# A change to a kernel

A Trainium2 kernel in raw Bass. Each change is traced through the code before it is run; then its result is given, and at the end why.

## The inputs

From the reference program:

~~~python
D_MODEL = 2048
BATCH = 1
SEQ = 256
DEPTH = 1
CHUNK = 64
HG_HEADS = 8
HG_DK = 128
HG_DV = 128
HG_WIDTH = HG_HEADS * HG_DV
AT_HEADS = 16
AT_DH = 64
AT_WIDTH = AT_HEADS * AT_DH
LEFT_CHUNKS = 8
BAND = (LEFT_CHUNKS + 1) * CHUNK
REL_CLIP = 256
N_REL = 2 * REL_CLIP + 1
D_FF = 4 * D_MODEL
N_BRANCH = 2
EPS = 1e-6
D_IN = 4 * HG_WIDTH + 3 * AT_WIDTH + N_BRANCH * D_MODEL
SPLIT_POINTS = (HG_WIDTH, 2 * HG_WIDTH, 3 * HG_WIDTH, 4 * HG_WIDTH,
                4 * HG_WIDTH + AT_WIDTH, 4 * HG_WIDTH + 2 * AT_WIDTH, 4 * HG_WIDTH + 3 * AT_WIDTH)
GRID_W = 64
GM_GROUPS = 8
GM_HEAD = 128
GM_WIDTH = GM_GROUPS * GM_HEAD
CHUNK_2 = 128
NA_HEADS = 16
NA_HEAD_DIM = 64
NA_WIDTH = NA_HEADS * NA_HEAD_DIM
NA_KR = 8
NA_KC = 16
IN_COLS = 2 * GM_WIDTH + 3 * NA_WIDTH + N_BRANCH * D_MODEL
D_FF_2 = 5504
CONV_W = 3
RMS_EPS = 1e-6
LN_EPS = 1e-5
NEG_INF = -1e30
_drawn_inputs = setup_inputs
def setup_inputs(seed=0):
    out = dict(first_inputs(seed))
    for name, value in second_inputs(seed + 1).items():
        if name != "x":
            out[name + "_2"] = value
    return out
def setup_inputs(seed=0):
    import zlib
    import numpy as np
    out = dict(_drawn_inputs(seed))
    spreads = {}
    factors = {'hg_norm_w': 6.794,
     'rel_bias': 5.947,
     'norm_mix_w': 4.459,
     'gm_ln_b_2': 8.0,
     'conv_b_2': 8.0,
     'norm_mlp_w': 8.0}
    for name, (base, spread) in spreads.items():
        noise = np.random.default_rng([zlib.crc32(name.encode()), seed]).standard_normal(out[name].shape)
        drawn = base * np.exp(spread * noise) if base else spread * noise
        out[name] = __import__('jax').numpy.asarray(drawn.astype(out[name].dtype))
    for name, factor in factors.items():
        out[name] = (out[name] * factor).astype(out[name].dtype)
    return out
~~~

## The kernel

This version passes the check below. Parts that the changes do not touch are left out, as marked.

~~~python
from contextlib import ExitStack
import concourse.bass as bass
import numpy as np
from concourse import mybir
F32 = mybir.dt.float32
F32R = mybir.dt.float32r
BF16 = mybir.dt.bfloat16
ALU = mybir.AluOpType
ACT = mybir.ActivationFunctionType
AX_X = mybir.AxisListType.X
ds = bass.ds
P = 128
T = 256
NT = T // P
# ... lines 15 to 22 left out
AT_SCALE = 64 ** -0.5
# ... lines 24 to 33 left out
KB = 8
# ... lines 35 to 39 left out
    def __init__(self, name, before, iters, blocks, tiles, crosses, shapes=None):
# ... lines 41 to 92 left out
def down_units(step):
    nk = FF2 % KB if step.group < 0 else KB
    return [(u // nk, u % nk, nk) for u in (2 * step.t, 2 * step.t + 1)]
# ... lines 96 to 107 left out
    out, before = {}, None
    for name, iters, blocks, tiles, crosses, shapes in plan:
        before = out[name] = Phase(name, before, iters, blocks, tiles, crosses, shapes)
# ... lines 111 to 121 left out
):
    ph = phases()
    last_phase = ph["ffn2last"]
    with ExitStack() as ctx:
# ... lines 126 to 136 left out
        XY = sb("XY", [P, KD, 2 * T], F32R)
        G = sb("G", [P, 2 * KD, T])
        Gf = G[:, :, :].rearrange("p a t -> p (a t)")
        U = G[:, 0:KD, :]
# ... lines 141 to 147 left out
        HS = sb("HS", [P, 4, 4, P])
# ... lines 149 to 158 left out
        probs = sb("probs", [P, NT, 2, T])
# ... lines 160 to 164 left out
        psE, psA, psT, psS, psX = (psum(n) for n in ("psE", "psA", "psT", "psS", "psX"))
# ... lines 166 to 169 left out
        mix_rs, mix_ln = small[:, 24:27], small[:, 28:31]
        tok_r1, tok_ln, tok_ms, tok_rs = (small[:, 40 + 2 * n:42 + 2 * n] for n in range(4))
        val_sum, val_mean, val_sq, val_rs = small[:, 48:52], small[:, 52:54], small[:, 54:56], small[:, 56:58]
        val_banks = [[acc[0], acc[1]], [psA, psE]]
        gain, shift = Gf[:, 0:WIDTH], Gf[:, WIDTH:2 * WIDTH]
        def head_value(kind, i):
            if i == HEADS - 1:
                return (v_nat, av_nat)[kind][:, :, :]
            return G[:, KD + 2 * i + kind, :].rearrange("p (a n) -> p a n", a=NT)
        def near_value(i):
            if i < 5:
                return G[:, (8, 9, 12, 16, 20)[i], :].rearrange("p (a n) -> p a n", a=NT)
            return (AT[:, 0:NT, :], v_nat[:, :, :], av_nat[:, :, :])[i - 5]
        def head2_bank(i, t):
            return acc[(7 * i + t) % 2]
        def values(a):
            return Gf[:, 24 * T + a * WIDTH:24 * T + (a + 1) * WIDTH]
        def wk(n):
            return work[:, n, 0:T]
        KQ = HS[:, 0, :, :].rearrange("p a t -> p (a t)")
        GT = HS[:, 1, :, :].rearrange("p a t -> p (a t)")
        def spans(n):
# ... lines 192 to 197 stand in the diff
            return x[:, T - 1:P - 1:-1]
        four_banks = [acc[0], acc[1], psT, psX]
        def ffn_bank(p, i, t):
            if p.name.startswith("ffn2"):
                return up_banks[(p.tile(i, t) - ph["ffn2first"].tbase) % 3]
            shift = -ffn_counts(p.name)[1] % 4 if p.name.endswith("first") else 0
            return four_banks[(t + shift) % 4]
        up_banks = [acc[0], acc[1], acc_first]
        down_banks = [[psT, psX], [psE, psA]]
        final_row = Gf[:, NT * D:(NT + 1) * D]
        final_last = Gf[:, (NT + 1) * D:(NT + 1) * D + NT * CHUNK]
        square_sums = small[:, 48:56]
        def token_part(a, c):
            return Gf[:, a * D + c * CHUNK:a * D + (c + 1) * CHUNK]
        def on_last_chunk(name, step):
            return name == "ffn2last" and down_units(step)[0][0] == LAST_CHUNK
        def complete(step):
            return step.kind == "up" and step.half == 1
        def gate_of(i, b):
            j, half = divmod(b, 2)
            return i * 16 + (4 * (j // 2) + 2 * half + j % 2)
        def mixed_before(b, blocks):
# ... lines 220 to 229 left out
        dve_step, act_step = sem("dve_step"), sem("act_step")
# ... lines 231 to 238 left out
        def S(name):
            if name not in names:
                names[name] = sem(name)
            return names[name]
# ... lines 243 to 245 left out
        def _(sp):
# ... lines 247 to 293 left out
            for a in range(NT):
                for c, (c0, c1) in enumerate(((0, OUT_ACT), (D - CHUNK, D))):
# ... lines 296 to 300 left out
        def _(pe):
            def products(p, i, b, bank, X, k0, first, last, nk=KB, col=0, width=P, operand=None, ks=None, used=1):
                s = p.slot(i, b)
                hi = w_hi[s][:, 0:nk * width].rearrange("p (k n) -> p k n", k=nk)
                lo = w_lo[s][:, 0:nk * width].rearrange("p (k n) -> p k n", k=nk)
                ks = range(nk) if ks is None else ks
                if col == 0 and ks[0] == 0:
                    pe.wait_ge(lo_ready, p.block(i, b) - RAW + 1)
                def high(k):
                    return nc.tensor.matmul(bank[:, :], hi[:, k, col:col + P], X[:, k0 + k, :],
                                            start=first and k == 0, stop=last and k == nk - 1 and k % 2 == 1,
                                            skip_group_check=True)
                def low(k):
                    return nc.tensor.matmul(bank[:, 0:T], lo[:, k, col:col + P], X[:, k0 + k, 0:T],
                                            start=False, stop=last and k == nk - 1 and k % 2 == 0, skip_group_check=True)
                for k in ks:
                    if operand is not None:
                        pe.wait_ge(*operand(k0 + k))
                    if k % 2 == 0:
                        high(k)
                        done = low(k)
                    else:
                        low(k)
                        done = high(k)
                if col + P == width and used:
                    done.then_inc(w_used, used)
            def value_products(p, b, X, banks, ready, turn=False):
# ... lines 328 to 332 left out
                for k in range(2):
# ... lines 334 to 336 left out
                    for a in range(NT):
# ... lines 338 to 343 left out
                        done = nc.tensor.matmul(bank[:, :], x_lo, hi[:, k, :], start=False, stop=last, skip_group_check=True)
                done.then_inc(w_used, 1)
            def raw_products(b, banks):
                pe.wait_ge(landed[b], 16)
                for k in range(2):
                    pe.wait_ge(u_ready, 2 * b + k + 1)
                    for a in range(NT):
                        done = nc.tensor.matmul(banks[a][:, :], U[:, 2 * b + k, a * P:(a + 1) * P],
                                                w_raw[b][:, k * CHUNK:(k + 1) * CHUNK],
                                                start=b + k == 0, stop=False, skip_group_check=True)
                done.then_inc(w_used, 1)
            def token_sums(n, col):
                for a in range(NT):
                    done = nc.tensor.matmul(psT[:, col + a:col + a + 1], sqacc[:, n, a * P:(a + 1) * P], ones[:, 0:1],
                                            start=True, stop=True)
                return done
# ... lines 360 to 363 left out
            def rms_sum(source=0, dst=psS):
# ... lines 365 to 392 left out
            def level_products(n):
                def job(i):
                    pe.wait_ge(S("kq_ready"), (LEVELS + 1) * i + n + 1)
                    if n >= 2:
                        pe.wait_ge(S("pairs_taken"), LEVELS * i + n - 1)
                    z, nb, bank = 1 << n, P >> (n + 1), pair_bank(n)
                    done = nc.tensor.matmul(bank[:, 0:P], HS[:, 3, 0, :], hs_view(P, [[2 * z, nb], [P + z, 2], [1, z]]), start=True, stop=True)
                    if n == 0:
                        for a in range(NT):
                            done = nc.tensor.matmul(bank[:, (a + 1) * P:(a + 2) * P], HS[:, 0, 3 * a, :], HS[:, 2, a, :],
                                                    start=True, stop=True)
                    done.then_inc(S("pairs_full"), 1)
                return job
            def tile_pairs(i):
                pe.wait_ge(S("kq_ready"), (LEVELS + 1) * i + LEVELS + 1)
                nc.tensor.matmul(psE[:, T:T + P], HS[:, 0, 0, :], HS[:, 0, 1, :], start=True, stop=True).then_inc(S("top_full"), 1)
            def scan_out(i):
                pe.wait_ge(S("pairs_taken"), LEVELS * (i + 1))
                pe.wait_ge(S("top_copied"), i + 1)
                v = head_value(0, i)
                nc.tensor.matmul(psE[:, 0:T], v[:, 0, :], AT[:, 0:2, :], start=True, stop=False, skip_group_check=True)
                nc.tensor.matmul(psE[:, P:T], v[:, 1, :], AT[:, 2, :], start=False, stop=True,
                                 skip_group_check=True).then_inc(S("o_full"), 1)
# ... lines 416 to 433 stand in the diff
                def job(i):
                    pe.wait_ge(S(f"probs_ready{x}"), i * 2 + 2)
                    for h, bank in enumerate((psT, psX)):
                        for n, (k, q) in enumerate(parts):
                            done = nc.tensor.transpose(bank[:, n * P:(n + 1) * P], probs[:, q, h, k * P:(k + 1) * P], ident[:, :])
                        done.then_inc(S(f"pT_full{x}"), 1)
                return job
            def attend(x):
                def job(i):
                    pe.wait_ge(S(f"pT_ready{x}"), i * 3 + 3)
                    av = head_value(1, i) if x == 1 else near_value(i)
                    for h in range(2):
                        nc.tensor.matmul(psS[64 * h:64 * h + 64, 0:T], av[:, 0, 64 * h:64 * h + 64],
                                         pT[:, 0:2, :] if h == 0 else wk(6), start=True, stop=False, skip_group_check=True)
                    for h in range(2):
                        dst = psS[64 * h:64 * h + 64, :]
                        if x == 1:
                            done = nc.tensor.matmul(dst[:, P:T], av[:, 1, 64 * h:64 * h + 64],
                                                    pT[:, 2, :] if h == 0 else wk(7)[:, 0:P],
                                                    start=False, stop=True, skip_group_check=True)
                        else:
                            done = nc.tensor.matmul(dst[:, 0:T], av[:, 1, 64 * h:64 * h + 64],
                                                    pT[:, 2:4, :] if h == 0 else wk(7),
                                                    start=False, stop=True, skip_group_check=True)
                    done.then_inc(S(f"attended{x}"), 1)
                return job
            after1 = {
                5: [level_products(0)],
                6: [level_products(1)],
                7: [level_products(2)],
# ... lines 464 to 471 stand in the diff
            for i in range(p.iters):
                in_tiles(p, i, XU, after1, lambda t: acc_first if t == 0 else acc[(t - 1) % 2])
            def branches(name):
                p = ph[name]
                X = XY if name == "branch1" else XU
                x = name[-1]
                for i in range(p.iters):
                    for b in range(p.blocks):
                        pe.wait_ge(acc_free, p.tile(i, b) - 3 + TILE_CREDIT)
                        if b < 2:
                            pe.wait_ge(acc_free, p.tbase - 1 + b + TILE_CREDIT)
                        if i + b == 0:
                            pe.wait_ge(S(f"ya_ready{x}"), HEADS - 1)
                            products(p, i, b, four_banks[0], X, 0, True, True, ks=range(KB - 1), used=0)
                        elif i == 0 and b == 1:
                            pe.wait_ge(S(f"yb_ready{x}"), HEADS)
                            products(p, i, b, four_banks[1], X, KB, True, True, used=0)
                            pe.wait_ge(S(f"ya_ready{x}"), HEADS)
                            products(p, i, 0, four_banks[0], X, 0, True, True, ks=(KB - 1,), used=2)
                        else:
                            products(p, i, b, four_banks[b % 4], X, KB * (b % 2), True, True)
            def out_projection(name):
# ... lines 494 to 507 left out
            def ffn(name, i, X, A, ready, operand=None, sums=0):
                p, tile, waited = ph[name], 0, set()
                for b, s in enumerate(FFN[name]):
# ... lines 511 to 520 left out
                    nk = FF2 % KB if s.group < 0 else KB
                    if s.group not in waited:
                        pe.wait_ge(ready, made(name, i, s.group) + nk)
                        waited.add(s.group)
# ... lines 525 to 531 left out
            def token_downs(p, i, b, s, A, halves, used):
# ... lines 533 to 536 left out
                for e, (c, k, nk) in enumerate(down_units(s)):
# ... lines 538 to 540 left out
                    for a in halves:
# ... lines 542 to 549 left out
                        done = nc.tensor.matmul(bank[:, :], x_lo, hi[:, e, :], start=False, stop=k == nk - 1, skip_group_check=True)
                if used:
                    done.then_inc(w_used, used)
                return done
# ... lines 554 to 559 left out
            for b in range(p.blocks):
                c = b // (KD // 2)
                if b in (KD, 3 * KD // 2):
                    pe.wait_ge(S("gv_ready"), NT * (c - 1))
                value_products(p, b, XY, val_banks[c % 2], one_by_one(x_ready, KD))
                if b == 3:
                    pe.wait_ge(sq_added, 2 * KD)
                    rms_sum()
                    pe.wait_ge(sq2_added, KD)
                    token_sums(0, 0)
                    token_sums(1, 2).then_inc(S("tok_sum"), 1)
                    rms_sum(1, psX)
            pe.wait_ge(S("ws_in"), 16)
            def mix(i):
                if i % 2:
                    return
                pe.wait_ge(S("vn_ready"), NT)
                pe.wait_ge(S("ya_z2"), i)
                for n in range(2 * NT):
                    h, a = i + n // NT, n % NT
                    done = nc.tensor.matmul(psA[:, n * P:(n + 1) * P], values(a)[:, h * P:(h + 1) * P],
                                            HS[:, 0:2, :, :].rearrange("p a b c -> p (a b c)")[:, ds(h * P, P)],
                                            start=True, stop=True)
# ... lines 583 to 590 stand in the diff
            p = ph["heads2"]
            for i in range(p.iters):
                in_tiles(p, i, XY, after2, lambda t: head2_bank(i, t))
            branches("branch2")
            out_projection("out2")
            ffn("ffn2first", 0, XU, XY, S("act2_ready"), operand=one_by_one(x_ready, 2 * KD), sums=3 * KD)
            for i in range(ph["ffn2"].iters):
                ffn("ffn2", i, XU, XY, S("act2_ready"))
            ffn("ffn2last", 0, XU, XY, S("act2_ready"))
            last = [(b, s) for b, s in enumerate(FFN["ffn2last"]) if on_last_chunk("ffn2last", s)]
            for b, s in last:
                done = token_downs(last_phase, 0, b, s, XY, (0,), 0)
            done.then_inc(S("first_half"), 1)
            for b, s in last:
                token_downs(last_phase, 0, b, s, XY, (1,), 1)
        @block.scalar
        def _(act):
            link = Link(act, act_step)
            act.dma_start(cols[:, :], columns).then_inc(v_in, 16)
            act.dma_start(ident[:, :], identity).then_inc(c_in, 16)
            act.preload_act_table_set("natural_log_exp_and_others")
            def round_block(p, i, b):
# ... lines 613 to 623 left out
            def rstd(dst, src, width, eps, tmp, done):
                link(act.activation(tmp, src, ACT.Ln, bias=eps, scale=1.0 / width))
                act.activation(dst, tmp, ACT.Exp, scale=-0.5).then_inc(done, 1)
            act.wait_ge(S("eps_set"), 4)
            for q in range(KD // 2):
                act.wait_ge(x_in[q], 16)
                act.activation(squares[:, 2 * q:2 * q + 2, :], hT[:, 2 * q:2 * q + 2, :], ACT.Square).then_inc(S("squared"), 1)
                if q % 2:
                    four = slice(2 * q - 2, 2 * q + 2)
# ... lines 633 to 638 left out
            def value_tile(c, a):
# ... lines 640 to 642 left out
                near = 4 if c < 2 else 3
                ins = act.activation(G[:, KD + 2 * h0 + kind:KD + 2 * (h0 + near - 1) + kind + 1:2, a * P:(a + 1) * P],
                                     bank[:, 0:near, :], ACT.Copy, scale=scale)
                if near == 3:
                    ins = act.activation((v_nat, av_nat)[kind][:, a, :], bank[:, 3, :], ACT.Copy, scale=scale)
                ins.then_inc(S("vals_out"), 1)
            for b in range(p.blocks):
                if b:
                    round_block(p, 0, b)
                if 4 <= b < KB:
                    four = slice(4 * b - 2 * KB, 4 * b - 2 * KB + 4)
# ... lines 654 to 660 left out
                if b == 10:
# ... lines 662 to 664 left out
                    rstd(rs[:, :], psS[:, 0:T], D, eps_rms, rs1[:, :], rs_ready)
# ... lines 666 to 690 left out
            def softmax_exp(a, nk, x, i):
                act.wait_ge(S(f"max_ready{x}"), i * 2 + a + 1)
                for h in range(2):
                    ins = act.activation(probs[:, a, h, 0:nk], probs[:, a, h, 0:nk], ACT.Exp,
                                         bias=soft[:, 1, a, h:h + 1], accum_out=soft[:, 2, a, h:h + 1])
                    ins.then_inc(S(f"exp_done{x}"), 1)
            def evac_pT(h, x, i):
# ... lines 698 to 700 left out
                    act.activation(pT[:, 0:n, :], psT[:, 0:n * P], ACT.Copy).then_inc(S(f"pT_ready{x}"), 1)
                else:
                    act.activation(wk(6), psX[:, 0:T], ACT.Copy).then_inc(S(f"pT_ready{x}"), 1)
                    act.activation(wk(7)[:, 0:(n - 2) * P], psX[:, T:n * P], ACT.Copy).then_inc(S(f"pT_ready{x}"), 1)
            def high_of_attention(x, i, X):
                act.wait_ge(S(f"attended{x}"), i + 1)
                act.activation(X[:, ds(i + HEADS, 1), 0:T], psS[:, 0:T].rearrange("p (a t) -> p a t", a=1),
                               ACT.Copy).then_inc(S(f"ybh_ready{x}"), 1)
            for i in range(p.iters):
                for b in range(p.blocks):
                    t = b // 2
                    if b == 0:
                        round_next(p, i, b)
                    if b % 2:
                        copy_cross(p, i, t, b, acc_first if t == 0 else acc[(t - 1) % 2])
                        round_next(p, i, b)
                    if b == 1:
                        sigmoid_of(0, "hf_z", "hf_sig", i)
                    if b and b % 2 == 0 and b not in (14, 16):
                        round_next(p, i, b)
                    if b == 3:
                        sigmoid_of(2, "hq_z", "hq_sig", i)
# ... lines 723 to 731 stand in the diff
                        act.activation(AT[:, 1, :], psE[:, T:T + P], ACT.Copy).then_inc(S("top_copied"), 1)
                        round_next(p, i, b)
                    if b == 16:
                        act.wait_ge(S("o_full"), i + 1)
                        act.activation(wk(0)[:, 0:P], psE[:, 0:P], ACT.Copy)
                        act.activation(wk(0)[:, P:T], turned(psE), ACT.Copy).then_inc(S("o_copied"), 1)
                        evac_pT(0, 1, i)
                        evac_pT(1, 1, i)
                        round_next(p, i, b)
                        if i == HEADS - 1:
                            act.preload_act_table_set("natural_log_exp_and_others")
                    if b == 17:
                        high_of_attention(1, i, XY)
                        act.wait_ge(S("o_sum"), i + 1)
                        link(act.activation(wk(5), psE[:, 0:T], ACT.Ln, bias=eps_rms, scale=1.0 / P))
                        act.activation(wk(5), wk(5), ACT.Exp, scale=-0.5).then_inc(S("o_rstd"), 1)
                        act.wait_ge(S("ya_z1"), i + 1)
                        act.activation(XY[:, ds(i, 1), 0:T], work[:, 0:1, 0:T], ACT.Copy).then_inc(S("yah_ready1"), 1)
            def free_cross(p, i, t):
                act.wait_ge(acc_free, p.tile(i, t) - 1 + TILE_CREDIT)
            def branches(name, X):
                p, x = ph[name], name[-1]
# ... lines 754 to 782 left out
            rstd(rs[:, :], psS[:, 0:T], D, eps_rms, rs1[:, :], rs_ready)
# ... lines 784 to 789 left out
            def ffn1(name, i):
                p, tile, c = ph[name], 0, 0
                for b, s in enumerate(FFN[name]):
# ... lines 793 to 808 left out
            def norms_one():
                act.wait_ge(stat_done, 3)
                link(act.activation(rs[:, :], psS[:, 0:T], ACT.Ln, bias=eps_rms, scale=1.0 / D))
# ... lines 812 to 822 left out
            def value_squares():
                act.wait_ge(S("tok_mean"), 3)
                for a in range(NT):
                    if a:
                        act.wait_ge(S("val_squared"), a)
                    act.activation(probs[:, :, :, :].rearrange("p a b c -> p (a b c)"), values(a), ACT.Square, bias=val_mean[:, a:a + 1],
# ... lines 829 to 846 left out
                    for a in range(NT):
                        for h in range(4):
                            ins = act.activation(near_value(4 * (c - 2) + h)[:, a, :], val_banks[c % 2][a][:, h * P:(h + 1) * P],
                                                 ACT.Copy, scale=tok_rs[:, a:a + 1])
                        ins.then_inc(S("av_out"), 1)
                if b in (7, 15):
                    act.wait_ge(S("tok_mean"), 2)
                    act.wait_ge(w_used, p.block(0, b) + 1)
                    for a in range(NT):
                        act.activation(values(a)[:, c * CHUNK:(c + 1) * CHUNK], val_banks[c][a][:, :], ACT.Gelu_apprx_tanh,
                                       scale=tok_rs[:, a:a + 1], accum_out=val_sum[:, 2 * c + a:2 * c + a + 1]).then_inc(S("gv_ready"), 1)
            p = ph["heads2"]
            round_block(p, 0, 0)
            for i in range(p.iters):
                for b in range(p.blocks):
                    t = b // 2
                    if b % 2:
                        copy_cross(p, i, t, b, head2_bank(i, t))
                    round_next(p, i, b)
                    if b == 1:
                        act.wait_ge(S("u_z"), i + 1)
                        act.activation(wk(0), wk(0), ACT.Gelu_apprx_tanh).then_inc(S("u_ready"), 1)
# ... lines 869 to 877 stand in the diff
                    if b == 12:
                        evac_pT(1, 2, i)
                    if b == 13:
                        high_of_attention(2, i, XU)
            branches("branch2", XY)
            out_projection("out2", XU, 2, C_FFN2)
            act.wait_ge(stat_done, 5)
            rstd(rs[:, :], psS[:, 0:T], D, eps_rms, rs1[:, :], rs_ready)
            def final_squares(c, halves):
                g = chunk_number("ffn2last", 0, FF2 // KB - 1, c)
                for a in halves:
                    act.wait_ge(S("chunk_out"), NT * g + a + 1)
                    if NT * c + a >= 2:
                        act.wait_ge(S("sqf_added"), NT * c + a - 1)
                    act.activation(probs[:, a, :, :].rearrange("p b c -> p (b c)"), token_part(a, c), ACT.Square,
                                   accum_out=square_sums[:, 4 * a + c:4 * a + c + 1]).then_inc(S("sqf_added"), 1)
            def conv_late(u, n):
                if u is None:
                    return
                if u.value == 0:
                    act.wait_ge(S("gate_conv"), n + 1)
                    act.activation(wk(4), wk(2), ACT.Silu).then_inc(S("gate_silu"), 1)
# ... lines 900 to 902 left out
            def ffn2(name, i, late):
                p, tile, c = ph[name], 0, 0
                for b, s in enumerate(FFN[name]):
# ... lines 906 to 941 left out
        def _(pool):
            def add_square(n):
                pool.wait_ge(sq_ready, n + 1)
                nc.gpsimd.tensor_tensor(sqacc[:, 0, :], sqacc[:, 0, :], sqb[:, 0, :], ALU.add).then_inc(sq_added, 1)
# ... lines 946 to 964 left out
            for b in range(p.blocks):
                add_square(KD + b)
                pool.wait_ge(sq2_ready, b + 1)
                nc.gpsimd.tensor_tensor(sqacc[:, 1, :], sqacc[:, 1, :], sqb[:, 1, :], ALU.add).then_inc(sq2_added, 1)
# ... lines 969 to 973 left out
        def _(dve):
# ... lines 975 to 987 left out
            def tile_sum(p, i, c, b, t, bank, dst):
                dve.wait_ge(cross_ready, p.cross(i, c) + 1)
                mark(V.tensor_tensor(dst, bank[:, 0:T], cross[:, p.cross(i, c) % 2, :], ALU.add), acc_free,
# ... lines 991 to 994 left out
            for n, (dst, value) in enumerate(((eps_rms, RMS_EPS), (eps_ln, LN_EPS), (small[:, 3:4], 0.0), (small[:, 4:5], 0.0))):
# ... lines 996 to 1000 left out
            def first_low_operands(n):
                four = slice(4 * n, 4 * n + 4)
# ... lines 1003 to 1012 left out
            def squares_sum(n):
                if n == KD // 2:
                    dve.wait_ge(S("squared"), KD // 2)
                if n > 1:
                    link(V.tensor_tensor(squares[:, 0:n, :], squares[:, 0:n, :], squares[:, n:2 * n, :], ALU.add))
                else:
                    mark(V.tensor_tensor(sqacc[:, 0, :], squares[:, 0, :], squares[:, 1, :], ALU.add), S("sq_first"), 1)
# ... lines 1020 to 1024 left out
            def lower_bounds():
                dve.wait_ge(S("lb_exp"), 1)
                link(V.tensor_tensor(lbt[:, 16:24], lbt[:, 0:8], lbt[:, 8:16], ALU.add))
# ... lines 1028 to 1040 left out
            def forget_gate(i):
                dve.wait_ge(S("hf_sig"), i + 1)
                for a, sig in enumerate((wk(4)[:, 0:P], turned(wk(4)))):
                    link(V.tensor_scalar(HS[:, 1, a, :], sig, omlb[:, ds(i, 1)], lbc[:, ds(i, 1)], ALU.mult, ALU.add))
                link(V.tensor_scalar(HS[:, 0, 0:4:3, :], HS[:, 1, 0:NT, :], -1.0, 1.0, ALU.mult, ALU.add))
            def widen_spans(n, i):
                z, nb = 1 << n, P >> n
                both = [[T + z, 2], [2 * z, nb], [1, z]]
                dve.wait_ge(S("pairs_full"), LEVELS * i + n + 1)
                ins = V.tensor_tensor(hs_view(0, both), hs_view(0, both),
                                      hs_view(spans(n).offset - KQ.offset + 1, [[-1, 2], [2, nb], [0, z]]), ALU.mult)
                if n < LEVELS - 1:
                    link(ins)
                    ins = gather_keys(n + 1)
                mark(ins, S("kq_ready"), (LEVELS + 1) * i + n + 2)
            def next_spans(n):
                old = spans(n).rearrange("p (b h) -> p h b", h=2)
                link(V.tensor_tensor(spans(n + 1), old[:, 0, :], old[:, 1, :], ALU.mult))
            def take_pairs(n, i):
                bank, both = pair_bank(n), AT[:, 0:3:2, :]
                if n == 0:
                    eye = masks[:, 0:1, :].bitcast(mybir.dt.uint16).to_broadcast([P, NT, P])
                    link(V.copy_predicated(both, eye, bank[:, P:3 * P].rearrange("p (a t) -> p a t", a=NT)))
                source = bank[:, 0:P].rearrange("p (a t) -> p a t", a=1).to_broadcast([P, NT, P])
                mark(V.copy_predicated(both, masks[:, 1 + 2 * n:3 + 2 * n, :].bitcast(mybir.dt.uint16), source),
                     S("pairs_taken"), LEVELS * i + n + 1)
            def softmax_front(a, nk, x, i):
                dve.wait_ge(S(f"scores_full{x}"), i * 2 + a + 1)
# ... lines 1069 to 1075 stand in the diff
                dve.wait_ge(S(f"exp_done{x}"), i * 4 + 2 * a + 2)
                link(V.reciprocal(soft[:, 3, a, :], soft[:, 2, a, :]))
                link(V.tensor_scalar(probs[:, a, 0, 0:nk], probs[:, a, 0, 0:nk], soft[:, 3, a, 0:1], None, ALU.mult))
                mark(V.tensor_scalar(probs[:, a, 1, 0:nk], probs[:, a, 1, 0:nk], soft[:, 3, a, 1:2], None, ALU.mult),
                     S(f"probs_ready{x}"), i * 2 + a + 1)
            def low_of_attention(x, i, X):
                dve.wait_ge(S(f"ybh_ready{x}"), i + 1)
                mark(V.tensor_tensor(X[:, ds(i + HEADS, 1), T:2 * T], psS[:, 0:T].rearrange("p (a t) -> p a t", a=1),
                                     X[:, ds(i + HEADS, 1), 0:T].bitcast(F32), ALU.subtract), S(f"yb_ready{x}"), i + 1)
            p = ph["vals1"]
            for b in range(p.blocks):
                low_part(p, 0, b)
                if b == 0:
                    first_low_operands(3)
                if b in (3, 4, 5, 6):
                    squares_sum(KD >> (b - 2))
                if b == 8:
                    bounds_front()
                if b == 12:
                    lower_bounds()
            link(V.memset(AT[:, :, :], 0.0))
            dve.wait_ge(S("masks_set"), 1)
            p = ph["heads1"]
            for i in range(p.iters):
                for b in range(p.blocks):
# ... lines 1101 to 1111 left out
                    if b == 1:
                        if i == 0:
                            dve.wait_ge(rs_ready, 1)
                        scaled_tile(p, i, 0, b, 0, bank, wk(0), S("hf_z"), i + 1)
                    if b == 2:
                        forget_gate(i)
                    if b == 3:
                        scaled_tile(p, i, 1, b, 1, bank, wk(2), S("hq_z"), i + 1)
                    if b == 4:
                        gate_query(i)
                    if b == 5:
                        scaled_tile(p, i, 2, b, 2, bank, wk(3), S("hg_z"), i + 1)
                    if b == 6:
                        dve.wait_ge(S("hg_sig"), i + 1)
                        if i == 0:
                            dve.wait_ge(S("hgw_in"), 16)
                        link(V.scalar_tensor_tensor(wk(3), wk(3), hgw, wk(4), ALU.mult, ALU.mult))
                    if b == 8:
                        dve.wait_ge(S("bias1_in"), 16 * i + 16)
                        link(V.memset(bias[0:64, :, P:P + 64], MASKED))
                    if b == 7:
                        scaled_tile(p, i, 3, b, 3, bank, wk(7), S("k_z"), i + 1)
# ... lines 1134 to 1144 stand in the diff
                        tile_sum(p, i, 5 + n, b, 5 + n, bank, wk(8))
                        ins = V.tensor_tensor(G[:, ds(i * 4 + n, 1), :], work[:, 8:9, 0:T],
                                              rs[:, :].rearrange("p (a t) -> p a t", a=1), ALU.mult)
                        if n == 3:
# ... lines 1149 to 1156 stand in the diff
                    if b == 17:
                        low_of_attention(1, i, XY)
                        dve.wait_ge(S("o_rstd"), i + 1)
                        link(V.tensor_tensor(wk(0), wk(0), wk(5), ALU.mult))
                        mark(V.tensor_tensor(wk(0), wk(0), wk(3), ALU.mult), S("ya_z1"), i + 1)
                        dve.wait_ge(S("yah_ready1"), i + 1)
                        mark(V.tensor_tensor(XY[:, ds(i, 1), T:2 * T], work[:, 0:1, 0:T],
                                             XY[:, ds(i, 1), 0:T].bitcast(F32), ALU.subtract), S("ya_ready1"), i + 1)
            def branches(name, X):
                p, x = ph[name], name[-1]
                for i in range(p.iters):
                    for b in range(p.blocks):
                        low_part(p, i, b)
                        j, half = divmod(b, 2)
                        at = 2 * (j % 2)
                        z = work[:, at + half:at + half + 1, 0:T]
                        tile_sum(p, i, b, b, b, four_banks[b % 4], wk(at + half))
                        gate = G[:, ds(gate_of(i, b), 1), :]
                        dve.wait_ge(S(f"gates_ready{x}"), i * 16 + b + 1)
                        link(V.tensor_tensor(z, z, gate, ALU.mult))
                        if half:
                            mark(V.tensor_tensor(wk(at), wk(at), wk(at + 1), ALU.add), S(f"mz_ready{x}"), i * 8 + j + 1)
# ... lines 1179 to 1183 left out
            def add_to_residual(p, i, b, t, bank, j):
                dve.wait_ge(w_used, p.block(i, b) + 1)
                h = hT[:, ds(j, 1), :]
                link(V.tensor_tensor(h, bank[:, 0:T].rearrange("p (a t) -> p a t", a=1), h, ALU.add))
                mark(V.tensor_tensor(h, bank[:, T:2 * T].rearrange("p (a t) -> p a t", a=1), h, ALU.add), acc_free,
# ... lines 1189 to 1206 left out
            def ffn1(name, i):
                p, tile, c = ph[name], 0, 0
                for b, s in enumerate(FFN[name]):
                    low_part(p, i, b)
                    bank = ffn_bank(p, i, tile)
                    if s.kind == "up" and s.half:
                        tile_sum(p, i, c, b, tile, bank, wk(0))
                        link(V.tensor_tensor(wk(0), wk(0), rs[:, :], ALU.mult))
                        n, at = made(name, i, s.group) + s.t, ring_half(s.group, s.t)
                        mark(V.scalar_tensor_tensor(wk(1), wk(0), 0.0, wk(0), ALU.max, ALU.mult), S("act1_z"), n + 1)
                        dve.wait_ge(S("act1_hi"), n + 1)
                        mark(V.tensor_tensor(XU[:, at, T:2 * T], wk(1), XU[:, at, 0:T].bitcast(F32), ALU.subtract),
# ... lines 1219 to 1230 left out
            def norms_one():
                dve.wait_ge(S("rs1_ready"), 1)
                dve.wait_ge(stat_done, 4)
                link(V.tensor_tensor(wk(8), psX[:, 0:T], rs1[:, :], ALU.mult))
# ... lines 1235 to 1243 left out
            def value_mean():
                dve.wait_ge(S("gv_ready"), 2 * NT)
                link(V.tensor_tensor(val_mean, val_sum[:, 0:2], val_sum[:, 2:4], ALU.add))
                mark(V.tensor_scalar(val_mean, val_mean, -1.0 / WIDTH, None, ALU.mult), S("tok_mean"), 3)
            def centre_values(a):
                dve.wait_ge(S("val_squared"), NT)
                dve.wait_ge(S("bs_in"), 48)
                link(V.scalar_tensor_tensor(values(a), values(a), val_mean[:, a:a + 1], gain, ALU.add, ALU.mult))
            def scale_values(a):
                dve.wait_ge(S("val_squared"), NT + 1)
                mark(V.scalar_tensor_tensor(values(a), values(a), val_rs[:, a:a + 1], shift, ALU.mult, ALU.add), S("vn_ready"), a + 1)
# ... lines 1255 to 1271 left out
            for i in range(p.iters):
                for b in range(p.blocks):
                    low_part(p, i, b)
                    t = b // 2
                    bank = head2_bank(i, t)
                    if b == 1:
                        scaled_tile(p, i, 0, b, 0, bank, wk(0), S("u_z"), i + 1)
                    if b == 3:
                        scaled_tile(p, i, 1, b, 1, bank, wk(7), S("k_z2"), i + 1)
                    if b == 5:
                        scaled_tile(p, i, 2, b, 2, bank, wk(6), S("qk_ready2"), i + 1)
                    if b == 6:
                        dve.wait_ge(S("mix_full"), i // 2 + 1)
                        bs = HS[:, 2:4, :, :].rearrange("p a b c -> p (a b) c")[:, ds(i, 1), :].to_broadcast([P, NT, P])
                        link(V.tensor_tensor(wk(1).rearrange("p (a t) -> p a t", a=NT), psA[:, i % 2 * T:(i % 2 + 1) * T].rearrange("p (a t) -> p a t", a=NT),
                                             bs, ALU.add))
                        dve.wait_ge(S("u_ready"), i + 1)
                        mark(V.tensor_tensor(wk(1), wk(1), wk(0), ALU.mult), S("ya_z2"), i + 1)
                        dve.wait_ge(S("yah_ready2"), i + 1)
                        mark(V.tensor_tensor(XU[:, ds(i, 1), T:2 * T], work[:, 1:2, 0:T],
                                             XU[:, ds(i, 1), 0:T].bitcast(F32), ALU.subtract), S("ya_ready2"), i + 1)
                        dve.wait_ge(S("bias2_in"), 64 * i + 64)
                        for h in range(2):
                            part = bias[:, h, :].rearrange("p (j k) -> p j k", k=64)
# ... lines 1296 to 1302 stand in the diff
                        tile_sum(p, i, 3 + n, b, 3 + n, bank, wk(8))
                        ins = V.tensor_tensor(G[:, ds(i * 4 + n, 1), :], work[:, 8:9, 0:T],
                                              rs[:, :].rearrange("p (a t) -> p a t", a=1), ALU.mult)
                        if n == 3:
# ... lines 1307 to 1315 stand in the diff
            branches("branch2", XY)
            out_projection("out2", XU, 2, C_FFN2)
            dve.wait_ge(S("conv_in"), 16)
            for val in range(2):
                for edge in (0, T + 1):
                    link(V.memset(work[:, val, edge:edge + 1], 0.0))
            dve.wait_ge(rs_ready, 4)
            def low_product(n, at):
                dve.wait_ge(S("act2_hi"), n + 1)
                mark(V.tensor_tensor(XY[:, at, T:2 * T], wk(5), XY[:, at, 0:T].bitcast(F32), ALU.subtract),
                     S("act2_ready"), n + 1)
            def ffn2(name, i, late):
                p, tile, c = ph[name], 0, 0
                for b, s in enumerate(FFN[name]):
                    low_part(p, i, b)
                    if late is not None:
                        low_product(*late)
                        late = None
                    if b and complete(FFN[name][b - 1]):
                        u = FFN[name][b - 1]
                        z, y = work[:, u.value, 1:T + 1], wk(2 + u.value)
                        n, at = made(name, i, u.group) + u.t, ring_half(u.group, u.t)
                        ch = n + u.value * FF2
                        dve.wait_ge(S("conv_first"), n * 2 + u.value + 1)
                        link(V.scalar_tensor_tensor(y, z, convc[:, 1, ds(ch, 1)], y, ALU.mult, ALU.add))
                        ins = V.scalar_tensor_tensor(y, work[:, u.value, 2:T + 2], convc[:, 2, ds(ch, 1)], y, ALU.mult, ALU.add)
                        if u.value == 0:
                            mark(ins, S("gate_conv"), n + 1)
                        else:
# ... lines 1345 to 1347 left out
                            late = (n, at)
# ... lines 1349 to 1354 left out
                    if s.kind == "down":
                        for chunk, k, nk in down_units(s):
                            if k == nk - 1 and not on_last_chunk(name, s):
# ... lines 1358 to 1364 left out
            def chunk_out(p, i, group, c, halves):
                g = chunk_number(p.name, i, group, c)
                for a in halves:
                    bank, h = down_banks[g % 2][a][:, :], token_part(a, c)
                    mark(V.tensor_copy(h, bank) if group < 0 else V.tensor_tensor(h, bank, h, ALU.add), S("chunk_out"), NT * g + a + 1)
# ... lines 1370 to 1379 left out
            for a in range(NT):
# ... lines 1381 to 1387 left out
                mark(V.tensor_reduce(tok_r1[:, a:a + 1], square_sums[:, 4 * a:4 * a + 4], AX_X, ALU.add), S("out_sum"), a + 1)
# ... lines 1389 to 1391 left out
def weight_block(a, name, i, b):
# ... lines 1393 to 1425 left out
    return np.concatenate([part(a["w_down_2"][0], first + k * P, 1, c * CHUNK, CHUNK) for c, k, nk in down_units(step)], axis=1)
# ... lines 1427 to 1470 left out
~~~

## The check

Each version is built for the chip and then run in the instruction-level simulator with its race detector on. The run must end, and the outputs must be finite and agree with the reference within bounds. A version can fail by a data race, a semaphore race, a deadlock, NaN or inf, wrong values, a read of memory that it has not written, or a refusal by the build. The simulator fills memory that was never written with NaN and refuses most reads of bytes that still belong to an earlier tile. The race detector takes semaphore waits and drains, with what follows from them, as order. Queue order serves between TensorE's matmuls and transposes, except in the row-tile case below; on another engine it does not order a compute instruction's write after an earlier compute instruction's read, whatever the distance. It also counts as data races, when nothing orders them, two engines on one PSUM bank and 32-partition quadrant, reads included; two matmuls from different row tiles of one tiling mode into one bank and quadrant; and two Pool instructions in which different Q7 cores both read or both write the same 16 partitions, the cores being counted from each operand's start partition. A wait on an engine's compute instruction covers its earlier compute instructions. Most reads of SBUF or PSUM bytes last written under another tensor's name are refused, padding included.

## Change 1, to the kernel above

~~~diff
--- before.py
+++ after.py
@@ -192,6 +192,9 @@
             return GT[:, 2 * T - (2 * T >> n):2 * T - (T >> n)]
         def hs_view(offset, dims):
             return bass.AP(tensor=KQ.tensor, offset=KQ.offset + offset, ap=[KQ.ap[0], *dims])
+        def score_columns(a, x):
+            near = P if x == 1 else T
+            return slice(a * near, a * near + (T if a else near))
         def pair_bank(n):
             return psE if n % 2 else psA
         def turned(x):
@@ -416,18 +419,16 @@
             def scan_rms(i):
                 pe.wait_ge(S("o_sq"), i + 1)
                 nc.tensor.matmul(psE[:, 0:T], ones[:, :], wk(4), start=True, stop=True).then_inc(S("o_sum"), 1)
-            def scores(a, nk, x):
+            def scores(x):
                 def job(i):
-                    if a == 0:
-                        pe.wait_ge(S(f"qk_ready{x}"), i + 1)
-                        pe.wait_ge(S(f"yb_ready{x}"), i)
-                    else:
-                        pe.wait_ge(S(f"scores_read{x}"), i * 2 + 1)
-                    for h, bank in enumerate((psS, psX)):
-                        q0 = 64 * h
-                        done = nc.tensor.matmul(bank[:, 0:nk], wk(6)[q0:q0 + 64, a * P:(a + 1) * P],
-                                                wk(7)[q0:q0 + 64, 0:nk], start=True, stop=True)
-                    done.then_inc(S(f"scores_full{x}"), 1)
+                    pe.wait_ge(S(f"qk_ready{x}"), i + 1)
+                    pe.wait_ge(S(f"yb_ready{x}"), i)
+                    for a in range(NT):
+                        for h, bank in enumerate((psS, psX)):
+                            q0, at = 64 * h, score_columns(a, x)
+                            done = nc.tensor.matmul(bank[:, at], wk(6)[q0:q0 + 64, a * P:(a + 1) * P],
+                                                    wk(7)[q0:q0 + 64, 0:at.stop - at.start], start=True, stop=True)
+                        done.then_inc(S(f"scores_full{x}"), 1)
                 return job
             def prob_transposes(x):
                 parts = [(0, 0), (0, 1), (1, 1)] if x == 1 else [(0, 0), (0, 1), (1, 0), (1, 1)]
@@ -464,8 +465,9 @@
                 8: [level_products(3)],
                 9: [level_products(4)],
                 10: [level_products(5)],
-                11: [level_products(6), scores(0, P, 1)],
-                13: [tile_pairs, scores(1, T, 1)],
+                11: [level_products(6)],
+                12: [scores(1)],
+                13: [tile_pairs],
                 16: [scan_out, prob_transposes(1)],
                 17: [attend(1), scan_rms],
             }
@@ -583,8 +585,7 @@
                 done.then_inc(S("mix_full"), 1)
             after2 = {
                 5: [mix],
-                6: [scores(0, T, 2)],
-                8: [scores(1, T, 2)],
+                6: [scores(2)],
                 11: [prob_transposes(2)],
                 13: [attend(2)],
             }
@@ -723,9 +724,8 @@
                     if b == 5:
                         act.wait_ge(S("q_ready"), i + 1)
                         sigmoid_of(3, "hg_z", "hg_sig", i)
-                    if b == 11:
+                    if b == 13:
                         softmax_exp(0, P, 1, i)
-                    if b == 13:
                         softmax_exp(1, T, 1, i)
                     if b == 14:
                         act.wait_ge(S("top_full"), i + 1)
@@ -869,9 +869,8 @@
                     if b == 6:
                         act.wait_ge(S("ya_z2"), i + 1)
                         act.activation(XU[:, ds(i, 1), 0:T], work[:, 1:2, 0:T], ACT.Copy).then_inc(S("yah_ready2"), 1)
-                    if b == 7:
+                    if b == 8:
                         softmax_exp(0, T, 2, i)
-                    if b == 9:
                         softmax_exp(1, T, 2, i)
                     if b == 11:
                         evac_pT(0, 2, i)
@@ -1069,7 +1068,7 @@
                 for h, bank in enumerate((psS, psX)):
                     c1 = P * a + T - 1
                     rel = bias[:, h, c1:(c1 - nk if c1 >= nk else None):-1]
-                    link(V.scalar_tensor_tensor(probs[:, a, h, 0:nk], bank[:, 0:nk], AT_SCALE, rel, ALU.mult, ALU.add))
+                    link(V.scalar_tensor_tensor(probs[:, a, h, 0:nk], bank[:, score_columns(a, x)], AT_SCALE, rel, ALU.mult, ALU.add))
                 mark(V.reduce_max(soft[:, 0, a, :], probs[:, a, :, 0:nk], AX_X), S(f"scores_read{x}"), i * 2 + a + 1)
                 mark(V.tensor_scalar(soft[:, 1, a, :], soft[:, 0, a, :], -1.0, None, ALU.mult), S(f"max_ready{x}"), i * 2 + a + 1)
             def softmax_back(a, nk, x, i):
@@ -1134,11 +1133,11 @@
                     if b == 9:
                         scaled_tile(p, i, 4, b, 4, bank, wk(6), S("qk_ready1"), i + 1)
                     if b == 14:
+                        softmax_back(0, P, 1, i)
                         softmax_back(1, T, 1, i)
                         low_part(p, i, b)
-                    if b == 11:
+                    if b == 12:
                         softmax_front(0, P, 1, i)
-                    if b == 13:
                         softmax_front(1, T, 1, i)
                     if b in (11, 13, 15, 17):
                         n = (b - 11) // 2
@@ -1149,8 +1148,6 @@
                             mark(ins, S("gates_z1"), i + 1)
                         else:
                             link(ins)
-                    if b == 12:
-                        softmax_back(0, P, 1, i)
                     if b == 16:
                         dve.wait_ge(S("o_copied"), i + 1)
                         mark(V.tensor_tensor(wk(4), wk(0), wk(0), ALU.mult), S("o_sq"), i + 1)
@@ -1296,7 +1293,6 @@
                             link(V.tensor_tensor(part, part, kTop[:, 0:64].rearrange("p (a k) -> p a k", a=1).to_broadcast([P, 6, 64]), ALU.add))
                     if b == 7:
                         softmax_front(0, T, 2, i)
-                    if b == 9:
                         softmax_front(1, T, 2, i)
                     if b in (7, 9, 11, 13):
                         n = (b - 7) // 2
@@ -1307,9 +1303,8 @@
                             mark(ins, S("gates_z2"), i + 1)
                         else:
                             link(ins)
-                    if b == 8:
+                    if b == 9:
                         softmax_back(0, T, 2, i)
-                    if b == 10:
                         softmax_back(1, T, 2, i)
                     if b == 13:
                         low_of_attention(2, i, XU)
~~~

### Trace

1. The hunks in order.
- New `score_columns(a, x)`: a column slice of a score bank for query tile `a`.
- PE `scores(x)`: both query tiles in one job, into `psS` and `psX` at `score_columns`. The wait on `scores_read{x}` is removed. `scores_full{x}` still gets +1 per `a`.
- `after1`: `scores(1)` at 12, replacing the jobs at 11 and 13.
- `after2`: `scores(2)` at 6, the job at 8 is removed.
- ACT heads1: both `softmax_exp` at b == 13.
- ACT heads2: both `softmax_exp` at b == 8.
- DVE `softmax_front`: reads `bank[:, score_columns(a, x)]`.
- DVE heads1: both fronts at b == 12, both backs at b == 14.
- DVE heads2: both fronts at b == 7, both backs at b == 9.

2. Columns. With x = 1, near = 128: a = 0 gives 0:128 and a = 1 gives 128:384. With x = 2, near = 256: a = 0 gives 0:256 and a = 1 gives 256:512. The widths 128/256 and 256/256 equal the `nk` passed to `softmax_front`, so the output, the bank slice and `rel` agree in shape. The psum allocation line is left out. `psX[:, T:n * P]` with four parts reaches column 512, and `rms_sum` and `attend` use `psS`. The printed lines show `psS` only up to column 256, so its width rests on sharing the `psum(n)` helper with `psX`. 512 fp32 is exactly one 2 KiB bank per partition (the Trainium skill, PSUM — Partial Sum Buffer), so both slices of one tensor lie in one bank.

3. Values. Every score matmul has `start=True, stop=True`. The a = 1 matmul clears the written-bits of the whole bank, not the data. Nothing accumulates afterwards onto columns of a = 0, so their scores stay readable. The operands `wk(6)[q0:q0 + 64, a*P:(a+1)*P]` and `wk(7)[q0:q0 + 64, 0:width]` cover the same ranges as before, written before `qk_ready{x}` = i + 1. The two heads start at partitions 0 and 64, so they are different row tiles. h = 0 always writes `psS` and h = 1 always writes `psX`, so no bank receives writes from two row tiles.

4. The removed wait. Before the change, a = 1 waited for `scores_read{x}` ≥ 2i + 1. That value is marked on the `reduce_max` that follows the two bank reads of `softmax_front(0, ...)`. The question is whether anything now orders the DVE reads for a = 0 against the PE matmuls for a = 1.

PE order for i = 0, x = 1:
- mm1: `psS[:, 0:128]`
- mm2: `psX[:, 0:128]`, `then_inc(scores_full1, 1)`, value 1
- mm3: `psS[:, 128:384]`
- mm4: `psX[:, 128:384]`, increment, value 2

`done.then_inc` sits inside `for a in range(NT)`, so the first increment comes with mm2.

DVE at b == 12: `softmax_front(0, P, 1, 0)` runs `dve.wait_ge(S("scores_full1"), i * 2 + a + 1)`, which is 1. This line is printed as unchanged. It then reads `psS[:, 0:128]` and `psX[:, 0:128]` on all 128 partitions. The wait covers mm1 and mm2 only. mm3 and mm4 write 128 output partitions, all four quadrants, of the same two banks. PE has no wait between mm2 and mm3.

5. Could another DVE wait cover mm3 and mm4 before that read? At b == 12, `low_part(p, i, b)` and the lines left out come first. Their bodies are not printed. `scores(1)` is the job after block 12, so a wait on `w_used` or `cross_ready` for block 12 or earlier covers only PE work ahead of the scores. The printed DVE work tied to block 13, `tile_sum` at b == 13, comes after both fronts in program order. No printed wait orders the a = 0 reads after mm4, and none orders mm3 after those reads. The Trainium skill, PSUM — Partial Sum Buffer, states that a TensorE write and a VectorE read on one bank and quadrant collide even at disjoint columns. The check counts this pair as a data race. It arises at i = 0 of heads1, and again at i = 3 (wait 7, increments 7 and 8) and i = 7 (wait 15, increments 15 and 16).

6. The same pair in heads2. `scores(2)` runs after block 6. `softmax_front(0, T, 2, i)` at b == 7 waits for 2i + 1 and reads columns 0:256, while mm3 and mm4 write 256:512. At b == 7 the front is printed ahead of `tile_sum(p, i, 3 + n, ...)`, so the wait tied to block 7 comes too late to order it. This is a second instance, later in the program than heads1.

7. Semaphore counts. `scores_full`, `max_ready`, `probs_ready` and `scores_read` still gain 2 per head and `exp_done` 4. The waits 2i + a + 1 and 4i + 2a + 2 are met by the same increments as before: 1, 2 and 2, 4 at i = 0, then 15, 16 and 30, 32 at i = 7. `scores_read` now has no printed waiter.

8. Deadlock in heads1. PE `scores(1)` needs `qk_ready1`, from DVE at b == 9, and `yb_ready1` ≥ i, from the previous head. DVE at b == 12 then blocks until PE has passed block 12. PE block 12 needs `lo_ready` ≥ block − RAW + 1. RAW and `low_part` are left out, but the earlier front at b == 11 waited on a job after block 11 at the same offset. ACT at b == 13 needs `max_ready1` from DVE b == 12. DVE at b == 14 needs `exp_done1` from ACT b == 13. `prob_transposes(1)` at 16 needs `probs_ready1` = 2i + 2 from DVE b == 14. Each printed dependency points to an earlier or equal block, so the printed lines form no cycle.

9. Deadlock in heads2. DVE b == 7 needs the PE job after block 6. ACT b == 8 needs DVE b == 7, DVE b == 9 needs ACT b == 8, and PE at 11 needs DVE b == 9. The chain runs forward.

10. Later and earlier users of the banks. `prob_transposes` writes `psX` after `probs_ready` = 2i + 2, which follows both fronts in the DVE stream, so that wait covers their reads. Scores of head i + 1 wait on `yb_ready` ≥ i + 1, marked on the last `psS` read in `low_of_attention`, which itself follows ACT's copy through `ybh_ready`. ACT's `psX` reads in `evac_pT` precede `ybh_ready` on the ACT stream and are covered by that wait. `probs` and `soft` are indexed by `a`, so back-to-back fronts, exps and backs touch disjoint bytes.

11. Weighing. Shapes, values, counts and the order of the waits hold on the printed lines. The one fault found is the unordered pair of steps 4 and 5: a DVE read of `psS`/`psX` released at `scores_full1` = 1 while PE's a = 1 matmuls write the same banks and quadrants. It is a missing order, not a matter of timing, so the detector should see it on every schedule, first at i = 0 of heads1. The heads2 pair ranks second. The forecast is a data race of the PSUM bank conflict kind.

Verdict before the run: it fails with a data race (chance of passing: 4 in 100).

### Result

The version failed with a data race.

~~~text
PsumBankConflict: PSUM bank conflict (core 0): DVE READ(psS) and the earlier PE WRITE(psS) both use PSUM bank 6, partitions 0-31, and nothing orders them: the earlier instruction is PE instruction #576 and engine DVE is only synchronized with PE instructions through #575.
Prior Instruction I-2797 :  PE Matmult out=[dt.float32@psS_set+128:[[512, 128], [1, 256]]] in=[dt.float32@work_set+1806:[[2322, 64], [1, 256]], dt.float32@work_set+1676:[[2322, 64], [1, 128]]] start_tensor_calc=True stop_tensor_calc=True tile_size=(64, 128) tile_position=(0, 0) 
Current Instruction I-24844 : DVE TensorScalarPtr wait:S[scores_full1]>=1 out=[dt.float32@probs_set:[[1024, 128], [1, 128]]] in=[dt.float32@psS_set:[[512, 128], [1, 128]], 0.125, dt.float32@bias_set+255:[[768, 128], [-1, 128]]] op0=AluOpType.mult reverse0=False op1=AluOpType.add reverse1=False apply_transpose=False is_tensor_scalar_addr=False is_scalar_tensor_tensor=True is_tensor_tensor_scan=False negate_second_output=False  update:S[dve_step]++1
Prior Instruction Traceback:
  File 
~~~

## Trying a fix

Steps 4 and 5 found it: the DVE read waits `scores_full1`>=1, so it covers PE only through #575, while #576 writes `psS` columns 128:384. Raising the shared wait in `softmax_front` to the pair's full count orders both banks, and mends heads2 (step 6).

~~~diff
--- before.py
+++ after.py
@@ -1065,5 +1065,5 @@
                      S("pairs_taken"), LEVELS * i + n + 1)
             def softmax_front(a, nk, x, i):
-                dve.wait_ge(S(f"scores_full{x}"), i * 2 + a + 1)
+                dve.wait_ge(S(f"scores_full{x}"), i * 2 + NT)
                 for h, bank in enumerate((psS, psX)):
                     c1 = P * a + T - 1
~~~

With `NT` = 2 every front waits for 2i + 2, which the a = 1 product into `psX` raises, so all four score matmuls of a head precede the first bank read. The count is reached without any DVE action between the two increments, and head i + 1 stays behind `yb_ready`, so no new deadlock or semaphore race appears. The remaining risk is a hidden fault in left-out lines, such as a bias load paced for the old order; it weighs little. Chance of passing: 90 in 100.

The patched version passed the check.

The pass confirms that with both fronts waiting for `i * 2 + NT` neither heads1 nor heads2 shows a conflict; the patched version was not run on a chip. The patch cures the fault: all four score matmuls of a head precede the first DVE read. It gives up only the overlap of the a = 0 front with the a = 1 products, which the shared banks forbid. `softmax_front` serves both phases, so no other printed place needs mending.

## Why change 1 failed

The deciding rule is in the Trainium skill, PSUM — Partial Sum Buffer: two engines on one bank and quadrant collide even at disjoint columns. Before the change, PE's wait on `scores_read{x}` kept the a = 1 matmuls behind DVE's a = 0 reads.

A chip would be harmed if the accesses overlap (not run): the page reports a `PSUM_COLLISION` error and mostly wrong data for the colliding reader.

The trace in hindsight. Steps 4 and 5 decided it, and they hold.

Step 2 rested on the left-out `psum` allocation; the row step 512 in `psS_set` settles that width. Step 5 rested on the unprinted `low_part`; synchronisation only through #575 settles that nothing there covered mm3. Step 8 guessed at `RAW` and `low_part`; the patched version keeps the same block positions and ends in the simulator, so no cycle forms there. The failing run reported only the heads1 pair; the heads2 pair of step 6 was never shown by a message, and the patched version does not have it.

To carry over. When matmuls that took turns in a PSUM bank are merged into disjoint columns of it, check that waits order each read by another engine before or after every matmul into that bank and quadrant, whatever its columns, and list what the removed wait had ordered. Here the reader's first wait had to reach the count of the last matmul, because PE no longer waits between the products.
